# A change to a kernel

A Trainium2 kernel in raw Bass. Each change is traced through the code before it is run; then its result is given, and at the end why.

## The inputs

From the reference program:

~~~python
D_MODEL = 2048
BATCH = 1
SEQ = 256
DEPTH = 1
CHUNK = 64
HEAD_DIM = 128
N_HEADS_SB = 8
N_HEADS_CA = 8
W_SB = N_HEADS_SB * HEAD_DIM
W_CA = N_HEADS_CA * HEAD_DIM
LEFT_CHUNKS = 8
BAND = (LEFT_CHUNKS + 1) * CHUNK
REL_CLIP = 128
N_REL = REL_CLIP + CHUNK
Q_BLOCK = 128
D_FF = -(-8 * D_MODEL // (3 * 256)) * 256
D_PLE = 256
EPS = 1e-6
NEG = -1e30
IN_COLS = 3 * W_SB + 3 * W_CA + 2 * D_MODEL
DEPTH_2 = 2
N_MEM = 256
SC_WIDTH = 1024
SC_KERNEL = 3
SSD_HEADS = 32
SSD_HEAD_DIM = 64
SSD_WIDTH = SSD_HEADS * SSD_HEAD_DIM
SSD_STATE = 128
SSD_GROUPS = 4
SSD_CONV = 4
SSD_CHUNK = 128
SSD_CONV_DIM = SSD_WIDTH + 2 * SSD_GROUPS * SSD_STATE
DT_MIN = 0.001
DT_MAX = 0.1
MLA_HEADS = 16
MLA_Q_RANK = 768
MLA_KV_RANK = 512
MLA_NOPE = 128
MLA_ROPE = 64
MLA_V = 128
MLA_WIDTH = MLA_HEADS * MLA_V
ROPE_THETA = 10000.0
MEM_HEADS = 4
MEM_HEAD_DIM = 128
MEM_WIDTH = MEM_HEADS * MEM_HEAD_DIM
EVEN_IN = sum(EVEN_SPLITS)
EVEN_OUT = SC_WIDTH + SSD_WIDTH + MEM_WIDTH
def setup_inputs(seed=0):
    out = dict(first_inputs(seed))
    for name, value in second_inputs(seed + 1).items():
        if name != "x":
            out[name + "_2"] = value
    return out
def setup_inputs(seed=0):
    import zlib
    import numpy as np
    out = dict(_drawn_inputs(seed))
    spreads = {}
    factors = {'g_ple': 5.52,
     'mem_norm_w_2': 8.0,
     'ssd_conv_b_2': 6.653,
     'mem_k0_2': 3.869,
     'mem_v0_2': 3.078,
     'norm1_w_2': 6.241,
     'mla_q_norm_w_2': 8.0,
     'mla_kv_norm_w_2': 8.0,
     'mem_k1_2': 3.312}
    for name, (base, spread) in spreads.items():
        noise = np.random.default_rng([zlib.crc32(name.encode()), seed]).standard_normal(out[name].shape)
        drawn = base * np.exp(spread * noise) if base else spread * noise
        out[name] = __import__('jax').numpy.asarray(drawn.astype(out[name].dtype))
    for name, factor in factors.items():
        out[name] = (out[name] * factor).astype(out[name].dtype)
    return out
~~~

## The kernel

This version passes the check below. Parts that the changes do not touch are left out, as marked.

~~~python
from contextlib import ExitStack
import numpy as np
import concourse.bass as bass
from concourse import mybir
F32 = mybir.dt.float32
F32R = mybir.dt.float32r
I32 = mybir.dt.int32
ALU = mybir.AluOpType
ACT = mybir.ActivationFunctionType
AX = mybir.AxisListType
P = 128
TOK = 256
TH = TOK // P
D = 2048
NBW = 512
UCH = 2
UW = UCH * NBW
RING = 4
LEAD = 3
# ... lines 20 to 26 left out
REL_CLIP, CHUNK = 128, 64
N_REL = REL_CLIP + CHUNK
OLW = 448
L_SCALE = 192 ** -0.5
EOUT_ORDER = [(b, k) for ks in (range(10), range(10, 14)) for b in range(2) for k in ks]
# ... lines 32 to 43 left out
U0, B0 = {}, {}
_u = _b = 0
for _n, _nb, _ub in STAGES:
    U0[_n], B0[_n] = _u, _b
    _u += (_nb or 1) * _ub
    _b += _nb
N_UNITS = _u + LEAD
class At:
    def __init__(self, k, i=0, per=0):
        self.k, self.i, self.per = k, i, per
    def __add__(self, n):
        return At(self.k + n, self.i, self.per)
    def times(self, n, plus=0):
        if isinstance(self.i, int):
            return n * (self.k + self.i * self.per) + plus
        return self.i * (n * self.per) + (n * self.k + plus)
    @property
    def slot(self):
        return self.k % RING
    def landed(self):
        if isinstance(self.i, int):
            return 16 * ((self.k + self.i * self.per) // RING + 1)
        return self.i * (16 * self.per // RING) + 16 * (self.k // RING + 1)
# ... lines 67 to 70 left out
def program(nc, io, ctx):
    stream = io["stream"]
    base = (nc.sbuf_base + 63) // 64 * 64
    def place(name, shape, dt, at):
        return nc.alloc_sbuf_tensor_at(name, shape, dt, offset=base + at)
    def sem(name):
        return ctx.enter_context(nc.semaphore(name))
    def dram(name, shape):
        return nc.dram_tensor(name, shape, F32, kind="Internal").ap()
    K = 1024
# ... lines 81 to 83 left out
    AT, WD = 48 * K, 80 * K
    END = WD + 88 * K
# ... lines 86 to 89 left out
    x_t = pair("x_t", 16, AT)
    mem_t = pair("mem_t", 16, WD)
# ... lines 92 to 97 left out
    xin = [place(f"xin{s}", [P, TH, NBW], F32, END + 8 * K + 4 * K * s) for s in range(2)]
    junk = place("junk", [P, TH * NBW], F32, END + 16 * K)
    ident = place("ident", [P, P], F32, END + 20 * K)
    gain = place("gain", [P, P], F32, END + 20 * K + 512)
# ... lines 102 to 105 left out
    total = place("total", [P, 32], F32, END + 23 * K + 576)
    mean = place("mean", [P, 32], F32, END + 23 * K + 704)
    T0 = WD + 32 * K
# ... lines 109 to 114 stand in the diff
    prob = {k: place(f"prob_{k}", [P, H3], F32, T0 + 13 * K + 1536 * n) for n, k in enumerate(kinds)}
    keep = place("keep", [P, H3], F32, T0 + 16 * K)
    drop = place("drop", [P, H3], F32, T0 + 18 * K)
    left = place("left", [P, H3], F32, T0 + 20 * K)
    p_t = [place(f"p_t{s}", [P, H3], F32, T0 + 22 * K + 1536 * s) for s in range(2)]
    sm = place("sm", [P, 8], F32, T0 + 29 * K)
    e_rows = place("e_rows", [8, H3], F32, T0 + 30 * K)
    bias = place("bias", [P, 8, H3], F32, T0 + 32 * K)
# ... lines 123 to 126 left out
    pl_row = place("pl_row", [P, TH, TOK], F32, END + 30 * K)
# ... lines 128 to 190 left out
    ps_s = ctx.enter_context(nc.psum_tensor("ps_s", [P, NBW], F32))
    ps_y = ctx.enter_context(nc.psum_tensor("ps_y", [P, NBW], F32))
# ... lines 193 to 203 left out
    def halves(a):
        return a.rearrange("(t p) n -> p t n", p=P)
    raw_landed = [sem(f"raw_landed{s}") for s in range(RING)]
    hi_ready = sem("hi_ready")
    lo_ready = sem("lo_ready")
    unit_used = sem("unit_used")
    sums_out = sem("sums_out")
# ... lines 211 to 216 stand in the diff
    squared = sem("squared")
    sum_ready = sem("sum_ready")
    mean_ready = sem("mean_ready")
    rstd_ready = sem("rstd_ready")
# ... lines 221 to 223 left out
    pe_once = sem("pe_once")
    act_once = sem("act_once")
    ones_ready = sem("ones_ready")
    e_built, e_out = sem("e_built"), sem("e_out")
# ... lines 228 to 244 left out
    late_in = sem("late_in")
    pl_mul, pl_sum = sem("pl_mul"), sem("pl_sum")
    small_in = sem("small_in")
# ... lines 248 to 250 left out
    m_qk_ps, m_qk, m_scores, m_max, m_max2, m_exp, m_inv, m_pt_ps, m_pt = (
        sem(f"m_{n}") for n in ("qk_ps", "qk", "scores", "max", "max2", "exp", "inv", "pt_ps", "pt"))
# ... lines 253 to 265 left out
    l_rot, l_qk_ps, l_qr_ps, l_qk, l_qr, l_scores, l_z, l_max, l_exp, l_inv, l_pt_ps, l_pt, l_y_ps, l_y = (
        sem(f"l_{n}") for n in ("rot", "qk_ps", "qr_ps", "qk", "qr", "scores", "z", "max", "exp", "inv",
# ... lines 268 to 271 left out
    TURN = {"mem": 0, "x": 4, "mix": 8, "ffn": 12, "ffo": 16, "ple": 27, "x3": 31,
            "sy": 35, "x4": 39, "oy": 43}
    STORED = {"mem": 0, "win": 2, "mix": 12, "ffo": 14, "gate": 16, "l2": 18,
              "sc": 24, "eout": 28, "omem": 30, "uq": 31, "ukv": 34, "oout": 38}
    LOADED = {"mem": 0, "x": 2, "mix": 4, "ffo": 6, "gate": 8, "eout": 10, "oout": 12}
    def blk(stage, b, i=0, nb=2):
        return At(B0[stage] + b, i, nb)
# ... lines 279 to 281 left out
    @block.sync
    def _(sp):
        def load(u):
# ... lines 285 to 293 stand in the diff
    def _(pool):
        def load_tile(src, b, slot, value):
            for s_, v_ in value:
                pool.wait_ge(s_, v_)
            pool.dma_start(xin[slot][:, :, :], src[:, :, bass.ds(b.times(NBW), NBW)])\
                .then_inc(xin_landed[slot], 16)
        def store_tile(dst, b, slot, s_, v_):
            pool.wait_ge(s_, v_)
            pool.dma_start(dst[:, :, bass.ds(b.times(NBW), NBW)], tile[slot][:, :, :])\
                .then_inc(tile_moved[slot], 16)
# ... lines 304 to 317 stand in the diff
        pool.wait_ge(zeroed, 1)
# ... lines 319 to 327 stand in the diff
                           pattern=[[1, P]], channel_multiplier=-1).then_inc(mask_ready, 1)
        pool.wait_ge(zeroed, 3)
        for at in (0, TOK):
            m = past[:, at:at + P]
            pool.affine_select(out=m, in_=m, compare_op=ALU.is_ge, fill=NEG, base=-1,
                               pattern=[[-1, P]], channel_multiplier=1).then_inc(mask_ready, 1)
        def norm(r):
# ... lines 335 to 343 stand in the diff
        pool.dma_start(bass.AP(d_skew.tensor, 0, [[8 * 4 * P + 1, P], [4 * P, 8], [1, H3]]),
                       bass.AP(d_e.tensor, 0, [[0, P], [4 * P, 8], [1, H3]])).then_inc(skewed, 16)
        pool.wait_ge(skewed, 16)
        pool.dma_start(bias[:, :, 0:P], d_skew[:, :, TOK - 1:H3 - 1]).then_inc(bias_in, 16)
        pool.dma_start(bias[:, :, P:H3], d_skew[:, :, P - 1:H3 - 1]).then_inc(bias_in, 16)
        pool.wait_ge(bias_in, 32)
        pool.memset(bias[0:CHUNK, :, CHUNK:P], NEG).then_inc(bias_ready, 1)
        pool.memset(bias[0:CHUNK, :, H3 - CHUNK:H3], NEG).then_inc(bias_ready, 1)
# ... lines 352 to 358 stand in the diff
            for b in range(2):
                store_tile(din_v, At(b, i, 2), b, sums_out, written(blk("win", b, i)))
        heads = [halves(d_in[:, 3072 * k:3072 * (k + 1)]).rearrange("p t (m h d) -> p t m h d", m=3, h=8)
                 for k in range(2)]
        def load_head(j, J, m):
            if J is not None:
                pool.wait_ge(at_y_ps, J)
            for t in range(TH):
                src = heads[j % 2][:, t, :, bass.ds(m, 1), :].rearrange("p m h d -> p m (h d)")
                pool.dma_start(qkv[j][:, t, :, :], src).then_inc(at_loaded[j], 16)
        store_tile(din_v, At(10), 0, sums_out, written(blk("win", 10)))
        pool.wait_ge(tile_moved[1], 16 * (STORED["win"] + 5 + 1))
        pool.wait_ge(tile_moved[0], 16 * (STORED["win"] + 6 + 1))
# ... lines 372 to 374 left out
        pool.wait_ge(tile_moved[1], 16 * (STORED["win"] + 6 + 1))
        def gate_pair(i, last):
# ... lines 377 to 381 left out
            if last:
                pool.wait_ge(at_z, 17)
                pool.wait_ge(tile_moved[0], 16 * (STORED["win"] + 9 + 1))
# ... lines 385 to 397 left out
        pool.wait_ge(tile_moved[1], 16 * (STORED["win"] + 9 + 1))
# ... lines 399 to 540 left out
        pool.dma_start(fin[:, :], io["final_norm"].partition_broadcast(P)).then_inc(late_in, 16)
        for b in range(4):
            free = [] if b < 2 else [(sums_out, B0["oout"] + b + 1)]
# ... lines 544 to 551 left out
    def _(pe):
        def unit(u, src, chunk, bank, first, last, width=NBW):
            pe.wait_ge(lo_ready, u.times(1, 1 + RING))
            s = u.slot
            for c in range(UCH):
                w = slice(c * width, (c + 1) * width)
                for t in range(TH):
                    a_hi = src[0][:, chunk + c, t * P:(t + 1) * P]
                    a_lo = src[1][:, chunk + c, t * P:(t + 1) * P]
                    out = acc[2 * bank + t][:, 0:width]
                    nc.tensor.matmul(out, a_hi, w_hi[:, s, w], start=first and c == 0, stop=False)
                    nc.tensor.matmul(out, a_hi, w_lo[:, s, w], start=False, stop=False)
                    mm = nc.tensor.matmul(out, a_lo, w_hi[:, s, w], start=False,
                                          stop=last and c == UCH - 1)
            mm.then_inc(unit_used, 1)
        def turn_tile(n, src, ready, value):
            pe.wait_ge(ready, value)
            for h in range(2):
                pe.wait_ge(turn_lo, n.times(2, h + 1))
                for c in range(2):
                    for t in range(TH):
                        at = (2 * h + c) * P
                        mm = nc.tensor.transpose(turn[h][:, (c * TH + t) * P:(c * TH + t + 1) * P],
                                                 src[:, t, at:at + P], ident[:, :])
                mm.then_inc(turned, 1)
        def source(turns, k):
            if k % 2 == 0:
                pe.wait_ge(turn_lo, 2 * (turns + k // 2) + 4)
        pe.sem_inc(unit_used, RING)
# ... lines 581 to 601 stand in the diff
                for k in range(8):
                    source(TURN["x"], k)
                    unit(At(U0["win"] + 8 * b + k, i, 16), x_t, UCH * k, b, k == 0, k == 7)
# ... lines 605 to 636 left out
        with pe.Fori(0, 4) as i:
            for b in range(2):
                pe.wait_ge(sums_out, blk("win", 12 + b, i).times(1, 1))
# ... lines 640 to 670 left out
        before = residual("mix", m_t, 8, TURN["mix"], TURN["ffn"], from_sums("mix"),
                          lambda: turn_tile(At(TURN["mix"] + 3), tile[0], tile_ready, 6))
# ... lines 673 to 683 left out
        before = residual("ffo", ff_t, 22, TURN["ffo"], TURN["ple"], from_sums("ffo"),
                          lambda: turn_tile(At(TURN["ffo"] + 10), tile[0], sums_out, B0["ffn"] + 21 + 3))
# ... lines 686 to 689 left out
        before = residual("gate", x_t, 8, TURN["ple"], TURN["x3"], lambda b: (tile_ready, 4 + b + 3), before)
        def mem_job(n, J, p):
            _, qk_, pr_, pt_, y_, th_, sm_ = mbuf[n]
# ... lines 693 to 730 left out
        def pair_of(stage, b0, i, per, units, src, chunk, beside=None, turns=None, before=None):
# ... lines 732 to 956 left out
        for b in range(4):
            n = B0["oout"] + b
            pe.wait_ge(sums_out, n + 1)
            for k in range(10):
                if b == 0:
                    latent_heads(32 + k)
                    if k >= 2:
                        pe.wait_ge(turn_lo, 2 * TURN["oy"] + k - 1 + 2)
                unit(At(U0["oout"] + 10 * b + k), o_t, (16 + UCH * k) % 20, n % 2, k == 0, k == 9)
    @block.scalar
    def _(act):
        def split(u):
            act.wait_ge(raw_landed[u.slot], u.landed())
            act.wait_ge(unit_used, u.times(1, 1))
            nc.scalar.activation(w_hi[:, u.slot, :], raw[:, u.slot, :], ACT.Copy).then_inc(hi_ready, 1)
        def splits(stage, units, first, i, per, hook=None):
            for k in range(units):
                if hook:
                    hook(k)
                split(At(U0[stage] + first + k + LEAD, i, per))
        def summed(u):
            act.wait_ge(unit_used, u.times(1, 1 + RING))
        def high(n, dst, b, g=None):
            for h in range(2):
                act.wait_ge(turned, n.times(2, h + 1))
                if g is None:
                    at = dst[0][:, bass.ds(b.times(4, 2 * h), 2), :].rearrange("p c t -> p (c t)")
                    last = nc.scalar.activation(at, turn[h][:, :], ACT.Copy)
                else:
                    for c in range(2):
                        at = dst[0][:, bass.ds(b.times(4, 2 * h + c), 1), :].rearrange("p c t -> p (c t)")
                        last = nc.scalar.activation(at, turn[h][:, c * TOK:(c + 1) * TOK], ACT.Copy,
                                                    scale=gain[:, bass.ds(b.times(4, 2 * h + c + g), 1)])
                last.then_inc(turn_hi, 1)
        def square(src, col, b, count):
            if count is not None:
                act.wait_ge(squared, count)
            for t in range(TH):
                last = nc.scalar.activation(junk[:, t * NBW:(t + 1) * NBW], src[:, t, :], ACT.Square,
                                            accum_out=stat[:, bass.ds(b.times(1, col + 4 * t), 1)])
            last.then_inc(squared, 1)
        def scale_out(u, s, stored, r):
            summed(u)
            act.wait_ge(tile_moved[s], stored)
            for t in range(TH):
                last = nc.scalar.activation(tile[s][:, t, :], acc[2 * s + t][:, :], ACT.Copy,
                                            scale=rstd[:, 2 * r + t:2 * r + t + 1])
# ... lines 1004 to 1030 stand in the diff
                splits("win", 8, 8 * b, i, 16)
                scale_out(At(U0["win"] + 8 * b + 7, i, 16), b, At(STORED["win"], i, 1).times(16, 16), 1)
        def attend(p, i):
            for j in range(4):
                J, m, s, kind = At(j, i, 4), At(j // 2, i, 2), j % 2, ("sb", "ca")[j % 2]
                if p == 3 * j:
                    act.wait_ge(at_qk_ps, J.times(1, 1))
                    act.wait_ge(at_scores, J.times(1, 1))
                    nc.scalar.activation(qk_t[s][:, :], turn[0][:, :], ACT.Copy).then_inc(at_qk, 1)
                if p == 3 * j + 1 and kind == "sb":
# ... lines 1041 to 1043 left out
                    nc.scalar.activation(keep[:, :], keep[:, :], ACT.Exp, scale=-1.0).then_inc(at_exp0, 1)
# ... lines 1045 to 1055 left out
                if p == 3 * j + 6:
                    act.wait_ge(at_y_ps, J.times(1, 3))
                    head = At(j // 2 + 8 * s, i, 2)
                    nc.scalar.activation(y_t[0][:, bass.ds(head.times(1), 1), :].rearrange("p c t -> p (c t)"),
                                         ps_y[:, 0:TOK], ACT.Copy).then_inc(at_y_hi, 1)
# ... lines 1061 to 1069 left out
        for n in range(4):
            def beside_out(k):
                if k == 1:
                    open_gates(n % 2, n // 2)
# ... lines 1074 to 1080 stand in the diff
            def tile_out(b):
                act.wait_ge(*ready(b))
                square(tile[b % 2], col, At(b), count + b if gate is None else count + 2 * b + 1)
                high(At(turns + b), dst, At(b), g)
            for b in range(4):
                splits(stage, units, b * units, 0, 0,
# ... lines 1087 to 1092 left out
        before = residual("mix", 8, TURN["ffn"], x_t, 32, 16, 8, from_sums("mix"),
                          lambda: high(At(TURN["mix"] + 3), m_t, At(3)))
        def ffn_pair(n, i, before):
            for b in range(2):
                splits("ffn", 8, 16 * n + 8 * b, i, 16, lambda k: before() if (b, k) == (0, TURN_AT) else None)
                if b == 0:
                    summed(At(U0["ffn"] + 16 * n + 7, i, 16))
                    act.wait_ge(rstd_ready, 3)
# ... lines 1101 to 1109 left out
        before = residual("ffo", 22, TURN["ple"], x_t, 48, 24, 12, from_sums("ffo"),
                          lambda: high(At(TURN["ffo"] + 10), ff_t, At(10)))
# ... lines 1112 to 1119 left out
        def ple_gate(b):
            summed(At(U0["gate"] + 8 * b + 7))
            act.wait_ge(rstd_ready, 4)
            act.wait_ge(pl_mul, b + 1)
            for t in range(TH):
                last = nc.scalar.activation(pl_sig[:, t, :], acc[2 * (b % 2) + t][:, :], ACT.Sigmoid,
                                            scale=rstd[:, 6 + t:7 + t])
# ... lines 1127 to 1129 left out
        before = residual("gate", 8, TURN["x3"], x3_t, 64, 40, 16, lambda b: (tile_ready, 4 + b + 3),
                          before, ple_gate)
        def scaled(u, bank, slot, stored, scale):
            summed(u)
            act.wait_ge(tile_moved[slot], stored)
            for t in range(TH):
                last = nc.scalar.activation(tile[slot][:, t, :], acc[2 * bank + t][:, :], ACT.Copy,
                                            scale=scale[:, t:t + 1])
            last.then_inc(sums_out, 1)
        def mem_job(n, J, p, dst, chunk):
            _, qk_, pr_, pt_, y_, th_, sm_ = mbuf[n]
            qkv_ = mqkv[n][J.k % len(mqkv[n])]
            if p == 0:
                act.wait_ge(m_qk_ps, J.times(1, 1))
                nc.scalar.activation(qk_[:, :], turn[0][:, :], ACT.Copy).then_inc(m_qk, 1)
                nc.scalar.activation(th_[:, :, :], qkv_[:, 3, :, :], ACT.Tanh, scale=0.5)
            if p == 2:
                act.wait_ge(m_max2, J.times(1, 1))
                for t in range(TH):
                    last = nc.scalar.activation(pr_[:, t * TOK:(t + 1) * TOK], ps_s[:, t * TOK:(t + 1) * TOK],
                                                ACT.Exp, scale=SCALE, bias=sm_[:, t:t + 1],
                                                accum_out=sm_[:, 2 + t:3 + t])
                last.then_inc(m_exp, 1)
            if p == 7:
# ... lines 1154 to 1160 stand in the diff
            act.wait_ge(cc, 3)
            scaled(At(U0["ein"] + 8 * b + 7), b, b, 16 * (STORED["l2"] + 1), scal)
        with act.Fori(0, 4) as i:
            for b in range(2):
                splits("ein", 8, 16 + 8 * b, i, 16,
                       lambda k: mem_job(0, At(0, i, 1), 8 * b + k - 4, z_t, At(16, i, 1).times(1)))
                scaled(At(U0["ein"] + 16 + 8 * b + 7, i, 16), b, b, At(STORED["l2"] + 1, i, 1).times(16, 16), scal)
        split(At(U0["dt"] + LEAD))
        def time_steps(p):
            if p == 1:
                act.wait_ge(dt_v, 1)
                nc.scalar.activation(dts[:, :], dtz[:, :], ACT.Abs).then_inc(act_once, 1)
                act.wait_ge(act_once, 5)
                nc.scalar.activation(dts[:, :], dts[:, :], ACT.Exp, scale=-1.0).then_inc(act_once, 1)
                act.wait_ge(act_once, 6)
                nc.scalar.activation(dts[:, :], dts[:, :], ACT.Ln, bias=1.0).then_inc(act_once, 1)
            if p == 4:
                act.wait_ge(dt_v, 5)
                nc.scalar.activation(d_end[:, :], d_end[:, :], ACT.Exp).then_inc(act_once, 1)
                nc.scalar.activation(e_ac[:, :], acum[:, 32:64], ACT.Exp).then_inc(act_once, 1)
# ... lines 1181 to 1188 left out
        def ssd(p, i, last_group):
            n = At(0, i, 1)
            if p == 0:
                act.wait_ge(s_ut, n.times(1, 1))
                for c in range(6):
                    bank = (turn[0], turn[1], ps_s)[c // 2]
                    ch = At(c, i, 4) if c < 4 else At(12 + 4 * (c - 3), i, 1)
                    last = nc.scalar.activation(cv[:, c, :], bank[:, c % 2 * TOK:(c % 2 + 1) * TOK], ACT.Identity,
                                                scale=col2[:, bass.ds(ch.times(1, 96), 1)],
# ... lines 1198 to 1231 left out
        def short(k, j):
# ... lines 1233 to 1235 left out
            if k == 7 * j + 8:
                act.wait_ge(c_y, j + 1)
                nc.scalar.activation(z_t[0][:, 20 + 4 * j:24 + 4 * j, :].rearrange("p c t -> p (c t)"),
                                     sc_y[:, :], ACT.Copy).then_inc(c_hi, 1)
# ... lines 1240 to 1252 left out
        for b in range(3):
            splits("olow", 8, 8 * b, 0, 0, lambda k: eout_tile(3) if (b, k) == (0, TURN_AT) else None)
            act.wait_ge(rstd_ready, 7)
# ... lines 1256 to 1261 left out
            if b == 1:
# ... lines 1263 to 1266 left out
                nc.scalar.activation(cosn[:, :, :], ang3[:, :, :], ACT.Sin).then_inc(act_once, 1)
# ... lines 1268 to 1273 left out
        last.then_inc(act_once, 1)
        def omem_beside(p):
            if p in (2, 4, 6, 8, 10):
                h = p // 2 - 1
                act.wait_ge(lat_ps, h + 1)
                for c in range(2):
                    last = nc.scalar.activation(lat_t[0][:, 2 * h + c, :], turn[h % 2][:, c * TOK:(c + 1) * TOK],
# ... lines 1281 to 1287 stand in the diff
            scaled(At(U0["omem"] + 8 * b + 7), (B0["omem"] + b) % 2, b, 16 * (STORED["omem"] + 1), c4)
        act.wait_ge(lat_r, 2)
        for b in range(6):
            for k in range(3):
# ... lines 1292 to 1294 left out
                split(At(U0["uq"] + p + LEAD))
# ... lines 1296 to 1305 left out
        def latent_heads(p):
            for J in range(16):
                s, q = J % 2, p - 2 * J
                if q == 0:
                    act.wait_ge(l_qk_ps, J + 1)
                    nc.scalar.activation(lqk[s][:, :], turn[0][:, :], ACT.Copy).then_inc(l_qk, 1)
                    act.wait_ge(l_qr_ps, J + 1)
                    nc.scalar.activation(lr[s][:, :], turn[1][0:64, 0:TOK], ACT.Copy).then_inc(l_qr, 1)
# ... lines 1314 to 1320 left out
            for n in range(4):
                for h in range(2):
                    if p == GATED + 8 * n + 2 * h:
                        act.wait_ge(turned, 2 * (TURN["oy"] + n) + h + 1)
                        w = slice(4 * n + 2 * h, 4 * n + 2 * h + 2)
                        nc.scalar.activation(o_t[0][:, w, :].rearrange("p c t -> p (c t)"), turn[0][:, :],
                                             ACT.Copy).then_inc(turn_hi, 1)
        act.wait_ge(cc, 4)
        for n in range(4):
# ... lines 1330 to 1338 left out
            for t in range(TH):
                nc.scalar.activation(tile[b][:, t, :], acc[2 * bank + t][:, :], ACT.Copy, scale=c4[:, t:t + 1])
                last = nc.scalar.activation(zgt[:, t, :], acc[2 * bank + t][:, :], ACT.Tanh,
                                            scale=scal[:, t:t + 1])
# ... lines 1343 to 1348 left out
    def _(dve):
# ... lines 1350 to 1354 left out
        def splits(stage, units, first, i, per, hook=None):
            for k in range(units):
                if hook:
                    hook(k)
                split(At(U0[stage] + first + k + LEAD, i, per))
        def summed(u):
            dve.wait_ge(unit_used, u.times(1, 1 + RING))
        def low(n, dst, b, g=None):
            for h in range(2):
                dve.wait_ge(turn_hi, n.times(2, h + 1))
                if g is None:
                    w = bass.ds(b.times(4, 2 * h), 2)
                    last = nc.vector.tensor_tensor(
                        dst[1][:, w, :].rearrange("p c t -> p (c t)"), turn[h][:, :],
                        dst[0][:, w, :].rearrange("p c t -> p (c t)").bitcast(F32), ALU.subtract)
                else:
                    for c in range(2):
                        w = bass.ds(b.times(4, 2 * h + c), 1)
                        last = nc.vector.scalar_tensor_tensor(
                            out=dst[1][:, w, :].rearrange("p c t -> p (c t)"),
                            in0=turn[h][:, c * TOK:(c + 1) * TOK],
                            scalar=gain[:, bass.ds(b.times(4, 2 * h + c + g), 1)],
                            in1=dst[0][:, w, :].rearrange("p c t -> p (c t)").bitcast(F32),
                            op0=ALU.mult, op1=ALU.subtract)
                last.then_inc(turn_lo, 1)
        def mean_squares(r, col, count):
            dve.wait_ge(squared, count)
# ... lines 1382 to 1385 left out
        def norm(r, col, count):
            mean_squares(r, col, count)
            nc.vector.tensor_scalar(mean[:, 2 * r:2 * r + 2], total[:, 2 * r:2 * r + 2], 1.0 / D, EPS,
                                    ALU.mult, ALU.add).then_inc(mean_ready, 1)
        dve.sem_inc(lo_ready, RING)
        dve.sem_inc(sums_out, 2)
        dve.sem_inc(tile_ready, 2)
        dve.sem_inc(turn_lo, 2)
        dve.sem_inc(at_z, 1)
        dve.sem_inc(at_pt, 1)
        dve.sem_inc(at_y_lo, 1)
        dve.sem_inc(ff_half, 1)
        dve.sem_inc(pl_mul, 1)
        dve.sem_inc(m_lo, 1)
        dve.sem_inc(lat_lo, 2)
        dve.sem_inc(l_z, 1)
# ... lines 1402 to 1413 stand in the diff
        nc.vector.tensor_copy(e_rows[:, P - 1:P - 1 + N_REL], rel).then_inc(e_built, 1)
        nc.vector.tensor_scalar(e_rows[:, 0:P - 1], ones[0:8, 0:P - 1], rel[:, 0:1], None, ALU.mult)\
# ... lines 1416 to 1425 stand in the diff
                splits("win", 8, 8 * b, i, 16)
        def attend(p, i):
            for j in range(4):
# ... lines 1429 to 1501 left out
        def residual(stage, units, turns, dst, g, add, before, norm_of=None):
# ... lines 1503 to 1524 left out
        before = residual("mix", 8, TURN["ffn"], x_t, 32, add_to("mix", 8),
                          lambda: low(At(TURN["mix"] + 3), m_t, At(3)))
# ... lines 1527 to 1551 left out
        before = residual("ffo", 22, TURN["ple"], x_t, 48, add_to("ffo", 22), lambda: next_ffn(10, 0))
# ... lines 1553 to 1571 left out
        before = residual("gate", 8, TURN["x3"], x3_t, 64, ple_add, before, (3, 24, 16))
        def mem_job(n, J, p, dst, chunk):
            _, qk_, pr_, pt_, y_, th_, sm_ = mbuf[n]
# ... lines 1575 to 1599 left out
            if p == 7:
                dve.wait_ge(m_hi, J.times(1, 1))
                nc.vector.scalar_tensor_tensor(
# ... lines 1603 to 1605 left out
                    op0=ALU.mult, op1=ALU.subtract).then_inc(m_lo, 1)
        r3 = rstd[:, 8:10]
        def first_norm(k):
# ... lines 1609 to 1613 left out
            if k == TURN_AT + 2:
                dve.wait_ge(rstd_ready, 5)
# ... lines 1616 to 1618 left out
                dve.wait_ge(cc, 2)
                nc.vector.tensor_scalar(mean[:, 10:12], mean[:, 10:12], 1.0 / D, EPS, ALU.mult, ALU.add)\
                    .then_inc(mean_ready, 1)
# ... lines 1622 to 1628 stand in the diff
        split(At(U0["dt"] + LEAD))
        def time_steps(p):
            if p == 0:
                summed(At(U0["dt"]))
                dve.wait_ge(cc, 3)
                for t in range(TH):
                    w = slice(32 * t, 32 * t + 32)
# ... lines 1636 to 1638 left out
            if p == 2:
                dve.wait_ge(act_once, 7)
# ... lines 1641 to 1643 left out
                for t in range(TH):
                    w = slice(32 * t, 32 * t + 32)
                    last = nc.vector.scalar_tensor_tensor(out=d_a[:, w], in0=dts[:, w], scalar=-1.0,
# ... lines 1647 to 1659 stand in the diff
                decays(At(0))
        def decays(n):
            dve.wait_ge(s_ac, n.times(16, 16))
# ... lines 1663 to 1974 left out
        dve.wait_ge(rstd_ready, 8)
        dve.wait_ge(late_in, 48)
# ... lines 1977 to 1987 left out
def kernel(**inputs):
# ... lines 1989 to 1992 left out
    mem = np.concatenate([a[n] for n in ("mem_k0_2", "mem_v0_2", "mem_k1_2", "mem_v1_2")], axis=1)
# ... lines 1994 to 2001 left out
    first = [14 * b + k for b, k in EOUT_ORDER]
    w1 = a["w_in1_2"]
    out1 = np.concatenate([a["w_out1_2"][D:], a["w_out1_2"][:D]])
    units = [tiles_of(mem), tiles_of(a["w_in"][0]),
# ... lines 2006 to 2008 left out
             tiles_of(ein[:, :10 * NBW]), dt, tiles_of(ein[:, 10 * NBW:]), tiles_of(short), out0[first], out0[28:],
             tiles_of(w1[:, :3 * OLW], OLW), tiles_of(w1[:, 3392:]), tiles_of(a["mla_w_uq_2"]),
             tiles_of(a["mla_w_ukv_2"]), tiles_of(w1[:, 3 * OLW:3392]), tiles_of(out1),
             np.zeros((LEAD, P, UW), np.float32)]
    stream = np.concatenate([np.pad(u, ((0, 0), (0, 0), (0, UW - u.shape[2]))) for u in units])
    gains = np.concatenate([a[n].reshape(-1, P) for n in (
# ... lines 2015 to 2024 stand in the diff
    arrays = {k: np.ascontiguousarray(v) for k, v in arrays.items()}
    nc = bacc.Bacc("TRN2", target_bir_lowering=False, num_devices=1)
    io = {k: nc.dram_tensor(k, v.shape, I32 if k == "positions" else F32, kind="ExternalInput").ap()
          for k, v in arrays.items()}
    io["out"] = nc.dram_tensor("out", (TOK, D), F32, kind="ExternalOutput").ap()
    build(nc, io)
    r = run(nc, [arrays], core_ids=[0])
    return r.results[0]["out"].reshape(1, TOK, D)
~~~

## The check

Each version is built for the chip and then run in the instruction-level simulator with its race detector on. The run must end, and the outputs must be finite and agree with the reference within bounds. A version can fail by a data race, a semaphore race, a deadlock, NaN or inf, wrong values, a read of memory that it has not written, or a refusal by the build. The simulator fills memory that was never written with NaN and refuses most reads of bytes that still belong to an earlier tile.

## Change 1, to the kernel above

~~~diff
--- before.py
+++ after.py
@@ -109,6 +109,8 @@
     qkv = [place(f"qkv{s}", [P, TH, 3, HD], F32, T0 + 3 * K * s if s < 2 else WD + 76 * K + 3 * K * (s - 2))
            for s in range(4)]
     qk_t = [place(f"qk_t{s}", [P, 2 * TOK], F32, T0 + 6 * K + 2 * K * s) for s in range(2)]
+    mem_c = place("mem_c", [P, 16, TOK], F32, T0)
+    x_c = [place(f"x_c{n}", [P, 4, TOK], F32, T0 + (16 + 4 * n) * K if n < 3 else T0) for n in range(4)]
     H3 = 3 * P
     kinds = ("sb", "ca")
     z = {k: place(f"z_{k}", [P, H3], F32, T0 + 10 * K + 1536 * n) for n, k in enumerate(kinds)}
@@ -211,6 +213,9 @@
     tile_ready = sem("tile_ready")
     tile_moved = [sem(f"tile_moved{s}") for s in range(2)]
     xin_landed = [sem(f"xin_landed{s}") for s in range(2)]
+    gain_in = sem("gain_in")
+    mem_in = sem("mem_in")
+    x_in = sem("x_in")
     turned = sem("turned")
     turn_hi = sem("turn_hi")
     turn_lo = sem("turn_lo")
@@ -285,9 +290,18 @@
             sp.wait_ge(lo_ready, u.times(1, 1))
             sp.dma_start(raw[:, u.slot, :], stream[bass.ds(u.times(1), 1), :, :].rearrange("a p n -> p (a n)"))\
               .then_inc(raw_landed[u.slot], 16)
-        with sp.Fori(0, N_UNITS // RING) as i:
+        def load_mem_c(k):
+            sp.dma_start(mem_c[:, 2 * k:2 * k + 2, :], io["mem_cols"][:, 2 * k:2 * k + 2, :]).then_inc(mem_in, 16)
+        load_mem_c(0)
+        sp.dma_start(gain[:, 0:122], io["gain_cols"]).then_inc(gain_in, 16)
+        for u in range(RING):
+            load(At(u))
+            load_mem_c(u + 1)
+        for k in range(RING + 1, 8):
+            load_mem_c(k)
+        with sp.Fori(0, N_UNITS // RING - 1) as i:
             for s in range(RING):
-                load(At(s, i, RING))
+                load(At(RING + s, i, RING))
         for u in range(N_UNITS // RING * RING, N_UNITS):
             load(At(u))
     @block.gpsimd
@@ -304,14 +318,7 @@
         def all_stored(count):
             for s in range(2):
                 pool.wait_ge(tile_moved[s], 16 * (count + 1))
-        pool.dma_start(tile[0][0:122, 0, 0:P], io["gain_rows"]).then_inc(tile_moved[0], 16)
-        pool.dma_start(tile[1][0:8, 0, 0:N_REL], io["rel_bias"]).then_inc(tile_moved[1], 16)
-        pool.dma_start(junk[0:120, 0:P], io["rows2"]).then_inc(small_in, 16)
-        pool.dma_start(junk[0:24, P:2 * P], io["rows3"]).then_inc(small_in, 16)
-        pool.dma_start(rowb[:, :], io["rowb"].partition_broadcast(P)).then_inc(small_in, 16)
-        pool.dma_start(inv[:, :], io["inv"].partition_broadcast(P)).then_inc(small_in, 16)
-        pool.dma_start(posi[:, :], io["positions"]).then_inc(small_in, 16)
-        pool.dma_start(pl_row[:, :, :], halves(io["p"])).then_inc(late_in, 16)
+        pool.sem_inc(tile_moved[0], 16)
         pool.memset(ident[:, :], 0.0).then_inc(zeroed, 1)
         pool.memset(past[:, :], 0.0).then_inc(zeroed, 1)
         pool.memset(expo[:, :], -0.5).then_inc(zeroed, 1)
@@ -319,9 +326,14 @@
         pool.affine_select(out=ident[:, :], in_=ident[:, :], compare_op=ALU.not_equal, fill=1.0, base=0,
                            pattern=[[-1, P]], channel_multiplier=1).then_inc(const_ready, 1)
         mem_v, x_v, dx_v = halves(io["mem"]), halves(io["x"]), [halves(a) for a in d_x]
-        for b in range(4):
-            free = [(turned, 2 * b - 2), (squared, b - 1)] if b >= 2 else []
-            load_tile(mem_v, At(b), b % 2, free)
+        pool.dma_start(tile[1][0:8, 0, 0:N_REL], io["rel_bias"]).then_inc(tile_moved[1], 16)
+        pool.wait_ge(raw_landed[0], 16)
+        for b in range(2):
+            load_tile(mem_v, At(b), b % 2, [])
+        pool.dma_start(col2[:, :], io["conv_cols"]).then_inc(small_in, 16)
+        pool.dma_start(rowb[:, :], io["rowb"].partition_broadcast(P)).then_inc(small_in, 16)
+        pool.dma_start(inv[:, :], io["inv"].partition_broadcast(P)).then_inc(small_in, 16)
+        pool.dma_start(posi[:, :], io["positions"]).then_inc(small_in, 16)
         pool.memset(tri[:, :], 1.0).then_inc(mask_ready, 1)
         pool.wait_ge(mask_ready, 1)
         pool.affine_select(out=tri[:, :], in_=tri[:, :], compare_op=ALU.is_ge, fill=0.0, base=0,
@@ -335,9 +347,16 @@
             pool.wait_ge(mean_ready, r + 1)
             pool.tensor_tensor(rstd[:, 2 * r:2 * r + 2], mean[:, 2 * r:2 * r + 2], expo[:, :], ALU.pow)\
                 .then_inc(rstd_ready, 1)
+        for b in range(2, 4):
+            load_tile(mem_v, At(b), b % 2, [(squared, b - 1)])
+        for n in range(4):
+            if n == 3:
+                pool.wait_ge(turn_lo, 2 * TURN["mem"] + 2 + 2)
+            pool.dma_start(x_c[n][:, :, :], io["x_cols"][:, 4 * n:4 * n + 4, :]).then_inc(x_in, 16)
         norm(0)
         for b in range(2):
-            load_tile(x_v, At(b), b, [(turned, 2 * b + 6), (squared, b + 3)])
+            load_tile(x_v, At(b), b, [(squared, b + 3)])
+        pool.dma_start(pl_row[:, :, :], halves(io["p"])).then_inc(late_in, 16)
         pool.wait_ge(e_built, 3)
         pool.dma_start(d_e[:, 0:H3], e_rows[:, :]).then_inc(e_out, 16)
         pool.wait_ge(e_out, 16)
@@ -352,7 +371,7 @@
         for b in range(4):
             store_tile(halves(d_mem), At(b), b % 2, sums_out, B0["mem"] + b + 3)
             if b < 2:
-                load_tile(x_v, At(b + 2), b, [(turned, 2 * b + 10), (squared, b + 5)])
+                load_tile(x_v, At(b + 2), b, [(squared, b + 5)])
         norm(1)
         din_v = halves(d_in)
         with pool.Fori(0, 5) as i:
@@ -581,21 +600,13 @@
         pe.sem_inc(at_scores, 2)
         pe.sem_inc(at_y_ps, 2)
         pe.sem_inc(l_y_ps, 2)
+        pe.sem_inc(turned, 16)
+        for b in range(4):
+            pe.wait_ge(sums_out, B0["mem"] + b + 1)
+            for k in range(8):
+                pe.wait_ge(turn_lo, 2 * TURN["mem"] + 2 + k + 1)
+                unit(At(U0["mem"] + 8 * b + k), mem_t, UCH * k, b % 2, k == 0, k == 7)
         pe.wait_ge(const_ready, 1)
-        pe.wait_ge(tile_moved[0], 16)
-        nc.tensor.transpose(ps_s[:, 0:122], tile[0][0:122, 0, 0:P], ident[0:122, 0:122]).then_inc(pe_once, 1)
-        pe.wait_ge(small_in, 80)
-        nc.tensor.transpose(ps_y[:, 0:120], junk[0:120, 0:P], ident[0:120, 0:120])
-        nc.tensor.transpose(ps_y[:, 120:144], junk[0:24, P:2 * P], ident[0:24, 0:24]).then_inc(pe_once, 1)
-        for b in range(4):
-            turn_tile(At(TURN["mem"] + b), xin[b % 2], xin_landed[b % 2], 16 * (b // 2 + 1))
-        with pe.Fori(0, 2) as i:
-            for b in range(2):
-                pe.wait_ge(sums_out, blk("mem", b, i).times(1, 1))
-                for k in range(8):
-                    source(TURN["mem"], k)
-                    unit(At(U0["mem"] + 8 * b + k, i, 16), mem_t, UCH * k, b, k == 0, k == 7)
-                turn_tile(At(TURN["x"] + b, i, 2), xin[b], xin_landed[b], At(LOADED["x"], i, 1).times(16, 16))
         with pe.Fori(0, 6) as i:
             for b in range(2):
                 pe.wait_ge(sums_out, blk("win", b, i).times(1, 1))
@@ -1004,27 +1015,46 @@
             last.then_inc(sums_out, 1)
         act.sem_inc(at_qk, 1)
         act.sem_inc(m_qk, 1)
-        act.wait_ge(pe_once, 1)
-        nc.scalar.activation(gain[:, 0:122], ps_s[:, 0:122], ACT.Copy).then_inc(act_once, 1)
-        act.wait_ge(pe_once, 2)
-        nc.scalar.activation(col2[:, 0:24], ps_y[:, 0:24], ACT.Copy)
-        nc.scalar.activation(col2[:, 24:144], ps_y[:, 24:144], ACT.Copy, scale=0.5).then_inc(act_once, 1)
-        act.wait_ge(act_once, 2)
+        def high_cols(dst, src, chunk, g):
+            for c in range(2):
+                last = nc.scalar.activation(dst[0][:, chunk + c, :], src[:, c, :], ACT.Copy,
+                                            scale=gain[:, g + chunk + c:g + chunk + c + 1])
+            last.then_inc(turn_hi, 1)
+        def mem_high(k):
+            act.wait_ge(mem_in, 16 * (k + 1))
+            high_cols(mem_t, mem_c[:, 2 * k:2 * k + 2, :], 2 * k, 0)
+        def x_high(k):
+            act.wait_ge(x_in, 16 * (k // 2 + 1))
+            high_cols(x_t, x_c[k // 2][:, 2 * (k % 2):2 * (k % 2) + 2, :], 2 * k, 16)
+        def mem_out(b):
+            act.wait_ge(rstd_ready, 1)
+            act.wait_ge(e_built, 3)
+            scale_out(At(8 * b + 7), b % 2, 16 * (STORED["mem"] + b // 2 + 1), 0)
+        def beside_mem(b, k):
+            if b == 0 and k + LEAD < 8:
+                mem_high(k + LEAD)
+            if (b, k) in ((0, 3), (0, 4), (1, 0), (1, 1)):
+                n = ((0, 3), (0, 4), (1, 0), (1, 1)).index((b, k))
+                act.wait_ge(xin_landed[n % 2], 16 * (n // 2 + 1))
+                square(xin[n % 2], 0, At(n), n or None)
+            if (b, k) == (1, 4):
+                mem_out(0)
+            if b in (1, 2) and k % 2 == 1:
+                x_high(4 * (b - 1) + k // 2)
+            if (b, k) in ((2, 2), (2, 4), (3, 2), (3, 4)):
+                n = ((2, 2), (2, 4), (3, 2), (3, 4)).index((b, k))
+                act.wait_ge(xin_landed[n % 2], 16 * (LOADED["x"] + n // 2 + 1))
+                square(xin[n % 2], 8, At(n), 4 + n)
+        act.wait_ge(gain_in, 16)
         for u in range(LEAD):
+            mem_high(u)
             split(At(u))
         for b in range(4):
-            act.wait_ge(xin_landed[b % 2], 16 * (b // 2 + 1))
-            square(xin[b % 2], 0, At(b), b or None)
-            high(At(TURN["mem"] + b), mem_t, At(b), 0)
-        with act.Fori(0, 2) as i:
-            for b in range(2):
-                splits("mem", 8, 8 * b, i, 16)
-                act.wait_ge(rstd_ready, 1)
-                act.wait_ge(e_built, 3)
-                scale_out(At(8 * b + 7, i, 16), b, At(STORED["mem"], i, 1).times(16, 16), 0)
-                act.wait_ge(xin_landed[b], At(LOADED["x"], i, 1).times(16, 16))
-                square(xin[b], 8, At(b, i, 2), At(4 + b, i, 2).times(1))
-                high(At(TURN["x"] + b, i, 2), x_t, At(b, i, 2), 16)
+            splits("mem", 8, 8 * b, 0, 0, lambda k: beside_mem(b, k))
+            if b:
+                mem_out(b)
+        act.wait_ge(small_in, 64)
+        nc.scalar.activation(col2[:, 24:144], col2[:, 24:144], ACT.Copy, scale=0.5).then_inc(act_once, 2)
         act.wait_ge(rstd_ready, 2)
         with act.Fori(0, 6) as i:
             for b in range(2):
@@ -1074,7 +1104,7 @@
                 if n and k == 2:
                     high(At(TURN["mix"] + n - 1), m_t, At(n - 1))
             splits("out", 8, 8 * n, 0, 0, beside_out)
-        act.wait_ge(pe_once, 3)
+        act.wait_ge(pe_once, 3 - 2)
         nc.scalar.activation(ple_t[0][:, :, :].rearrange("p c t -> p (c t)"), ps_s[:, :], ACT.Copy)\
             .then_inc(act_once, 1)
         def residual(stage, units, turns, dst, g, col, count, ready, before, gate=None):
@@ -1154,7 +1184,7 @@
                 act.wait_ge(m_yt_ps, J.times(1, 1))
                 nc.scalar.activation(dst[0][:, bass.ds(chunk, 1), :].rearrange("p c t -> p (c t)"),
                                      ps_y[:, TOK:2 * TOK], ACT.Copy, scale=0.5).then_inc(m_hi, 1)
-        act.wait_ge(small_in, 80)
+        act.wait_ge(small_in, 64)
         nc.scalar.activation(a_exp[:, :], rowb[:, 32:64], ACT.Exp).then_inc(act_once, 1)
         for b in range(2):
             splits("ein", 8, 8 * b, 0, 0, lambda k: before() if (b, k) == (0, TURN_AT) else None)
@@ -1281,7 +1311,7 @@
                                                 ACT.Copy, scale=gain[:, 112 + 2 * h + c:113 + 2 * h + c])
                 last.then_inc(lat_hi, 1)
             if p == 14:
-                act.wait_ge(pe_once, 6)
+                act.wait_ge(pe_once, 6 - 2)
                 nc.scalar.activation(kr_t[:, :], ps_s[0:64, 0:TOK], ACT.Copy).then_inc(act_once, 1)
         for b in range(2):
             splits("omem", 8, 8 * b, 0, 0, lambda k: omem_beside(8 * b + k))
@@ -1402,12 +1432,27 @@
         dve.sem_inc(l_pt, 2)
         dve.sem_inc(l_y, 1)
         nc.vector.memset(ones[:, :], 1.0).then_inc(ones_ready, 1)
-        dve.wait_ge(act_once, 2)
+        def low_cols(dst, src, chunk, g, n):
+            dve.wait_ge(turn_hi, n + 1)
+            for c in range(2):
+                last = nc.vector.scalar_tensor_tensor(
+                    out=dst[1][:, chunk + c, :], in0=src[:, c, :], scalar=gain[:, g + chunk + c:g + chunk + c + 1],
+                    in1=dst[0][:, chunk + c, :].bitcast(F32), op0=ALU.mult, op1=ALU.subtract)
+            last.then_inc(turn_lo, 1)
+        def mem_low(k):
+            low_cols(mem_t, mem_c[:, 2 * k:2 * k + 2, :], 2 * k, 0, 2 * TURN["mem"] + k)
+        def x_low(k):
+            low_cols(x_t, x_c[k // 2][:, 2 * (k % 2):2 * (k % 2) + 2, :], 2 * k, 16, 2 * TURN["x"] + k)
+        def beside_mem(b, k):
+            if b == 0 and k + LEAD < 8:
+                mem_low(k + LEAD)
+            if (b, k) == (1, 3):
+                norm(0, 0, 4)
+            if b in (1, 2) and k % 2 == 1:
+                x_low(4 * (b - 1) + k // 2)
         for u in range(LEAD):
+            mem_low(u)
             split(At(u))
-        for b in range(4):
-            low(At(TURN["mem"] + b), mem_t, At(b), 0)
-        norm(0, 0, 4)
         dve.wait_ge(ones_ready, 1)
         rel = tile[1][0:8, 0, 0:N_REL]
         dve.wait_ge(tile_moved[1], 16)
@@ -1416,10 +1461,8 @@
             .then_inc(e_built, 1)
         nc.vector.tensor_scalar(e_rows[:, P - 1 + N_REL:H3], ones[0:8, 0:H3 - N_REL - P + 1],
                                 rel[:, N_REL - 1:N_REL], None, ALU.mult).then_inc(e_built, 1)
-        with dve.Fori(0, 2) as i:
-            for b in range(2):
-                splits("mem", 8, 8 * b, i, 16)
-                low(At(TURN["x"] + b, i, 2), x_t, At(b, i, 2), 16)
+        for b in range(4):
+            splits("mem", 8, 8 * b, 0, 0, lambda k: beside_mem(b, k))
         norm(1, 8, 8)
         with dve.Fori(0, 6) as i:
             for b in range(2):
@@ -1622,7 +1665,7 @@
             if k == TURN_AT + 4:
                 dve.wait_ge(rstd_ready, 6)
                 nc.vector.tensor_tensor(scal[:, :], rstd[:, 10:12], r3, ALU.mult).then_inc(cc, 1)
-        dve.wait_ge(small_in, 80)
+        dve.wait_ge(small_in, 64)
         splits("ein", 16, 0, 0, 0, first_norm)
         with dve.Fori(0, 4) as i:
             splits("ein", 16, 16, i, 16, lambda k: mem_job(0, At(0, i, 1), k - 4, z_t, At(16, i, 1).times(1)))
@@ -1647,13 +1690,13 @@
                                                           in1=a_exp[:, :], op0=ALU.mult, op1=ALU.mult)
                 last.then_inc(dt_v, 1)
             if p == 3:
-                dve.wait_ge(pe_once, 4)
+                dve.wait_ge(pe_once, 4 - 2)
                 nc.vector.tensor_copy(acum[:, :], ps_y[:, 64:128]).then_inc(dt_v, 1)
                 dve.wait_ge(dt_v, 4)
                 nc.vector.tensor_tensor(d_end[:, :], ps_y[:, 128:160], acum[:, 0:32], ALU.subtract)\
                     .then_inc(dt_v, 1)
             if p == 5:
-                dve.wait_ge(pe_once, 5)
+                dve.wait_ge(pe_once, 5 - 2)
                 nc.vector.tensor_copy(ac_t[:, :], ps_s[0:64, 0:P]).then_inc(dt_v, 1)
                 dve.wait_ge(act_once, 9)
             if p == 14:
@@ -2015,10 +2058,12 @@
         "mem_norm_w_2", "g_mix", "g_ffn", "g_ple", "norm0_w_2", "norm1_w_2", "ssd_norm_w_2",
         "mla_q_norm_w_2", "mla_kv_norm_w_2")])
     arrays = {
-        "stream": stream, "gain_rows": gains, "x": a["x"][0], "mem": a["mem_2"][0], "p": a["p"][0, 0],
+        "stream": stream, "gain_cols": gains.T, "x": a["x"][0], "mem": a["mem_2"][0], "p": a["p"][0, 0],
+        "mem_cols": a["mem_2"][0].T.reshape(16, P, TOK).transpose(1, 0, 2),
+        "x_cols": a["x"][0].T.reshape(16, P, TOK).transpose(1, 0, 2),
         "rel_bias": a["rel_bias"][0], "g_final": a["g_final"], "final_norm": a["final_norm_w_2"],
-        "rows2": np.concatenate([a[n].reshape(-1, P) for n in ("sc_conv_w_2", "ssd_conv_w_2")]),
-        "rows3": a["ssd_conv_b_2"].reshape(-1, P),
+        "conv_cols": np.concatenate([a[n].reshape(-1, P) for n in (
+            "sc_conv_w_2", "ssd_conv_w_2", "ssd_conv_b_2")]).T,
         "rowb": np.concatenate([a[n] for n in ("ssd_dt_bias_2", "ssd_a_log_2", "ssd_d_2")]),
         "inv": (10000.0 ** (-np.arange(32) / 32)).astype(np.float32), "positions": a["positions_2"].reshape(TH, P).T,
     }
~~~

### Trace

1. The hunks, in order.
- Placement: `mem_c` is 16·256·4 = 16 KiB at T0. `x_c[0..2]` are 4 KiB each at T0+16K, 20K, 24K. `x_c[3]` is at T0.
- New semaphores `gain_in`, `mem_in`, `x_in`.
- SP: eight `load_mem_c` DMAs and a gain DMA are woven around the first four stream loads. The loop starts at unit 4.
- Pool: row loads removed, `sem_inc(tile_moved[0], 16)` added, `conv_cols` loaded into `col2`, four `x_c` loads, waits on `turned` dropped.
- PE: setup and mem/x transposes removed, `turned` raised by 16, mem units gated per chunk pair.
- ACT: `high_cols` from SBUF, squares and x work beside the mem splits, `act_once` raised by 2.
- `pe_once` thresholds fall by 2, and `small_in` falls from 80 to 64.
- DVE: `low_cols`, and `norm(0)` beside the mem splits.
- Host: transposed inputs.

2. Layout. `mem_t` takes two halves of 16 KiB, WD to WD+32K = T0, so it does not meet `mem_c`. `x_c[0..2]` end at T0+28K. `sm` is at 29K, `e_rows` at 30K and `bias` at 32K, so none is touched. `qkv[0..1]`, `qk_t`, `z`, `prob`, `keep`, `drop`, `left` and `p_t` are shared, but they belong to attention, after the win stage has begun; those win units wait on `turn_lo`. Any tensor in left-out lines between 25K and 28K cannot be judged.

3. Does `x_c[3]` overwrite live `mem_c`? It covers T0 to T0+4K, chunks 0 to 3, read by `mem_high(0)`, `mem_high(1)` and their lows. Pool waits `turn_lo, 2 * TURN["mem"] + 2 + 2`, which is 4. The initial 2 plus `mem_low(0)` and `mem_low(1)` make 4, and each low waits for its high through `turn_hi`. `x_c[3]` is therefore ordered after the reads.

4. Host values. `x.T.reshape(16, P, TOK).transpose(1, 0, 2)` puts feature 128·c+p at partition p, chunk c, as a transposed tile has it. `gain_cols` is [128, 122], with mem gains at 0 and `g_mix` at 16, matching g = 0 and 16. `conv_cols` has 24+96+24 = 144 columns, the order of the old transposes, and columns 24:144 are still halved. All arrays pass through `ascontiguousarray`.

5. Counts. `turned` gets 16 at once, as 8 tiles × 2 did. `turn_hi` gets 8+8 = 16. `turn_lo` gets 2+16 = 18. In win, k = 0 asks 2·4+4 = 12 and k = 6 asks 18; both are met. `pe_once` loses two increments and every printed threshold loses two. `act_once` still totals 2 after setup, then ple makes 3, `a_exp` 4, Abs 5. The Trainium skill's overview lists compute semaphore increments as 1, and `.then_inc(act_once, 2)` departs from that; whether the builder refuses it does not show in the printed lines, so it stays a small risk.

6. Can the mem phase deadlock? ACT does `mem_high(0..2)` with splits 0..2, then at (0,0) `mem_high(3)` and split 3. SP's first four loads need `lo_ready` 1..4, given by `sem_inc(lo_ready, RING)`. PE unit 0 needs `turn_lo` 3, from `mem_low(0)`. At (0,3) and (0,4) ACT squares tiles 0 and 1. Pool then reloads on `squared` 1 and 2, and (1,0), (1,1) bring `squared` to 4. DVE runs `norm(0)` at (1,3). Pool issues `x_c`, then computes `rstd`, and ACT's `mem_out(0)` at (1,4) needs `unit_used` 12, which is eight finished units. Split 14 is done by then, so this proceeds.

7. A later trip. Unit 16 needs `sums_out` 3, the initial 2 plus `mem_out(0)`. ACT at (2,2) needs `xin_landed[0]` 48, from Pool's x load after `squared` 3. The stores need `sums_out` 3, 4, 5, 6, and `mem_out(2)` needs `tile_moved[0]` 32: the manual 16 plus store 0. At the end DVE's `norm(1, 8, 8)` needs eight squares, the last at (3,4). No cycle is found.

8. Who covers the removed waits? DVE no longer waits `act_once, 2` for `gain`. ACT waits `gain_in, 16` before its first `turn_hi`, and DVE waits `turn_hi`, so `gain` is ordered. ACT's halved `col2` is read in `ssd`, after `act.wait_ge(act_once, 5)`. `small_in` has four DMAs and is waited for at its full 64, so no partial count matters there.

9. Now the landing waits for `mem_c`. SP issues `load_mem_c(0)`, the gain DMA, then each stream load followed by `load_mem_c(u + 1)`, then pieces 5 to 7. Every piece does `.then_inc(mem_in, 16)` on the one semaphore. Nothing on SP waits for a piece before the next: `load` waits only for `lo_ready` 1..4, already supplied. Eight increments of 16 can therefore be pending together.

10. ACT waits `act.wait_ge(mem_in, 16 * (k + 1))`. For k = 0 the threshold is 16. Is it met only by piece 0? The Trainium skill's DMA page says each of up to 16 engines posts its own +1, and that with two DMAs in flight on one semaphore the wait for an earlier one can pass on the later one's early completions. By the count alone, eight engines finishing pieces 0 and 1 give 8+8 = 16 while the other eight engines have not landed piece 0. A `mem_high` whose wait passes so would read unfilled partitions of its piece of `mem_c`.

11. Can the queue order close it? All pieces are issued by SP, but the same page denies FIFO completion per issuing engine. Strong ordering holds only within each SDMA engine; it does not make all 16 engines pass piece 0 before any passes piece 1. For k = 3 the threshold 64 can likewise include increments of pieces 4 to 7. Only k = 7, threshold 128, is the full sum. The suspicion stands.

12. `x_in` has the same shape. Pool issues n = 0, 1, 2 with no wait between them, and only n = 3 waits, on `turn_lo`, not on `x_in`. ACT waits `x_in, 16 * (k // 2 + 1)`, that is 16, 32, 48, 64. Threshold 16 can be filled from three transfers.

13. Contrast with the rest. `raw_landed` and `xin_landed` are per slot, with the next load in a slot gated by a consumer count (`lo_ready`, `squared`). The new `pool.wait_ge(raw_landed[0], 16)` is safe: unit 4's load into slot 0 waits for `lo_ready` 5, which needs unit 0 split after landing. `bias_in` is waited for at its total of 32. The partial waits on `mem_in` and `x_in` lack such protection.

14. Ranking. The `mem_in` wait at 16 is first on ACT's path, before any product is formed. `x_in` follows. The stale read of unfilled `mem_c` bytes is a consequence that depends on timing; the ambiguous wait exists on every schedule. The increment of 2 is a lesser risk. The forecast is a semaphore race on `mem_in`.

Verdict before the run: it fails with a semaphore race (chance of passing: 17 in 100).

### Result

The version failed with a semaphore race.

~~~text
SemaphoreRace: Activation (I-9676) waits for semaphore $114 mem_in >= 32, which can be met by SP (I-207) (incremented it to 32) and also by SP (I-219) (incremented it to 128): on hardware the wait may pass after either.
~~~

## Trying a fix

Steps 9 to 12 found it. For `mem_in >= 32`, I-207's increment to 32 counts, while I-219's to 128 is ordered after neither wait nor counted ones. Waits need a group's total: ten more semaphores exceed the supply, so `gain_in` takes pieces 0 to 2. `x_in` slips likewise.

~~~diff
--- before.py
+++ after.py
@@ -292,5 +292,6 @@
               .then_inc(raw_landed[u.slot], 16)
         def load_mem_c(k):
-            sp.dma_start(mem_c[:, 2 * k:2 * k + 2, :], io["mem_cols"][:, 2 * k:2 * k + 2, :]).then_inc(mem_in, 16)
+            sp.dma_start(mem_c[:, 2 * k:2 * k + 2, :], io["mem_cols"][:, 2 * k:2 * k + 2, :])\
+              .then_inc(gain_in if k < LEAD else mem_in, 16)
         load_mem_c(0)
         sp.dma_start(gain[:, 0:122], io["gain_cols"]).then_inc(gain_in, 16)
@@ -1022,8 +1023,9 @@
             last.then_inc(turn_hi, 1)
         def mem_high(k):
-            act.wait_ge(mem_in, 16 * (k + 1))
+            if k >= LEAD:
+                act.wait_ge(mem_in, 16 * (8 - LEAD))
             high_cols(mem_t, mem_c[:, 2 * k:2 * k + 2, :], 2 * k, 0)
         def x_high(k):
-            act.wait_ge(x_in, 16 * (k // 2 + 1))
+            act.wait_ge(x_in, 64)
             high_cols(x_t, x_c[k // 2][:, 2 * (k % 2):2 * (k % 2) + 2, :], 2 * k, 16)
         def mem_out(b):
@@ -1046,5 +1048,5 @@
                 act.wait_ge(xin_landed[n % 2], 16 * (LOADED["x"] + n // 2 + 1))
                 square(xin[n % 2], 8, At(n), 4 + n)
-        act.wait_ge(gain_in, 16)
+        act.wait_ge(gain_in, 16 * (1 + LEAD))
         for u in range(LEAD):
             mem_high(u)
~~~

`gain_in` receives four increments and is waited for at 64, `mem_in` five at 80, `x_in` four at 64. Every wait takes its semaphore's whole sum, so no uncounted increment remains, and no semaphore is added. SP issues all pieces before any gated load, and `x_c[3]` needs only `mem_low(1)`, so no cycle forms. The remaining risk is a later race or a data hazard in left-out lines that this fault hid. Chance of passing: 83 in 100.

The patched version stopped with an error in the simulator.

~~~text
RuntimeError: Attempt to update semaphore #109 tile_moved0 in software dma but it must start at 0 and instead its value is 16
~~~

### A second try, on top of the first

The race on `mem_in` is no longer reported, and a fault that it hid now shows. The message names `tile_moved0`: a DMA issued by Pool must find it at 0 when it first updates it, but it holds 16. Change 1 replaced the `gain_rows` DMA, which raised it by 16, with `pool.sem_inc(tile_moved[0], 16)`. The first DMA on it is then `store_tile` of mem tile 0, after `mem_out(0)`. The later thresholds, 16 for `mem_out(0)` and 32 for `mem_out(2)`, need that first 16, so dropping the line would deadlock. A real DMA issued by Pool can supply it. A small load into `tile[0]`, like the `rel_bias` load into `tile[1]`, keeps every count. `tile_moved[1]` already starts with a DMA, and no other printed `sem_inc` raises a DMA's semaphore.

~~~diff
--- before.py
+++ after.py
@@ -320,5 +320,5 @@
             for s in range(2):
                 pool.wait_ge(tile_moved[s], 16 * (count + 1))
-        pool.sem_inc(tile_moved[0], 16)
+        pool.dma_start(tile[0][0:8, 0, 0:N_REL], io["rel_bias"]).then_inc(tile_moved[0], 16)
         pool.memset(ident[:, :], 0.0).then_inc(zeroed, 1)
         pool.memset(past[:, :], 0.0).then_inc(zeroed, 1)
~~~

The semaphore is 0 when this load first updates it, and its 16 arrives as before. ACT first writes `tile[0]` in `mem_out(0)`, after waiting for 16, so the load cannot land on live data, and store 0 brings the count to 32 only after that wait. No threshold or semaphore changes. A further fault after the first store, such as a data race over the region at `T0` in left-out lines, remains the main risk. Chance of passing: 84 in 100.

The patched version passed the check.

The pass, not on a chip, confirms both patches together. They cure both faults, with more order than piecewise landing needs: `mem_high(0)` waits for gain and three pieces, `mem_high(3)` for all, `x_high(0)` for `x_c[3]`. The priming load's data goes unread. "Waits need a group's total": gated issue also serves. "exceed the supply" rests on left-out lines. "needs only `mem_low(1)`": Pool also first waits for `squared` 1 and 2.

## Why change 1 failed

The deciding rule is from the Trainium skill's DMA page: a DMA's 16 counts arrive engine by engine, so a later DMA's early counts can fill an earlier threshold. Before the change, the mem and x tiles landed on `xin_landed`, one semaphore per slot, and a slot was reloaded only after `turned` and `squared` showed its tile consumed.

The same page gives the second rule, which the first try's run bears out for a DMA issued by Pool: a DMA's semaphore must be 0 at its first use by a DMA. Before the change, the `gain_rows` load was that first use of `tile_moved[0]`.

A chip could be harmed by the first fault too: the page records stale partitions measured on trn2 from such a wait. This kernel itself was not run there.

The trace in hindsight. The forecast of the race was right, and steps 9 to 11 decided it. Step 14 puts the wait at 16 first on ACT's path, while the message names 32, which step 11's reasoning covers. Step 12's second place, `x_in`, is mended in the patched version by a wait for the full 64.

The trace missed the second fault. Steps 1 and 7 name the manual 16 on `tile_moved[0]`, but treat it only as a count and do not ask whether a DMA issued by Pool may start from it.

The doubt in step 5 over `.then_inc(act_once, 2)` is settled for this check: the patched version keeps that line and passes. Step 2 rests on the left-out definition of `pair` for the extent of `mem_t`.

To carry over. When a change puts several DMAs on one semaphore and waits for less than their total, check that each increment that a wait does not count is ordered after that wait, or after the increments that it counts. Gated issue gives that order; a semaphore for each piece in flight, or a wait for the total, leaves no uncounted increment. When it adds a `sem_inc`, or puts one in a DMA's place, check that the semaphore still stands at 0 when a DMA issued by Pool first updates it.
